# A change to a kernel

A Trainium2 kernel in raw Bass. Each change is traced through the code before it is run; then its result is given, and at the end why.

## The inputs

From the reference program:

~~~python
D_MODEL = 1024
BATCH = 1
SEQ = 1024
DEPTH = 1
HEAD_DIM = 64
N_SWA_HEADS = 8
N_SWA_KV = 2
WINDOW = 128
BLOCK = 128
N_DSA_HEADS = 4
N_IDX_HEADS = 4
IDX_DIM = 64
TOPK_MAX = 256
N_MEM_HEADS = 4
MEM_LEN = 256
N_BRANCH = 3
D_FF = 4 * D_MODEL
ROPE_THETA = 10000.0
EPS = 1e-6
SWA_WIDTH = N_SWA_HEADS * HEAD_DIM
SWA_KV_WIDTH = N_SWA_KV * HEAD_DIM
DSA_WIDTH = N_DSA_HEADS * HEAD_DIM
MEM_WIDTH = N_MEM_HEADS * HEAD_DIM
IN_SPLITS = (SWA_WIDTH, SWA_KV_WIDTH, SWA_KV_WIDTH,
             DSA_WIDTH, HEAD_DIM, HEAD_DIM,
             N_IDX_HEADS * IDX_DIM, IDX_DIM, N_IDX_HEADS,
             MEM_WIDTH, N_BRANCH * D_MODEL)
D_IN = sum(IN_SPLITS)
D_MIX = D_MODEL
D_MLSTM = D_MIX // 2
D_POOL = D_MIX - D_MLSTM
N_MLSTM_HEADS = 4
HEAD_DIM_2 = D_MLSTM // N_MLSTM_HEADS
POOL_WINDOWS = (2, 4, 8, 16)
N_POOL_GROUPS = len(POOL_WINDOWS)
POOL_GROUP_DIM = D_POOL // N_POOL_GROUPS
N_DIRS = 2
N_GATE_COLS = N_DIRS * 2 * N_MLSTM_HEADS
D_FF_2 = 4 * D_MODEL
CHUNK = 128
def setup_inputs(seed=0):
    out = dict(first_inputs(seed))
    for name, value in second_inputs(seed + 1).items():
        if name != "x":
            out[name + "_2"] = value
    return out
def setup_inputs(seed=0):
    import zlib
    import numpy as np
    out = dict(_drawn_inputs(seed))
    spreads = {}
    factors = {'g_mix': 5.251,
     'b_gate': 8.0,
     'sinks': 33.816,
     'g_mem': 8.0,
     'g_mlp': 2.777,
     'b_igate_2': 41.58,
     'g_head_2': 5.01}
    for name, (base, spread) in spreads.items():
        noise = np.random.default_rng([zlib.crc32(name.encode()), seed]).standard_normal(out[name].shape)
        drawn = base * np.exp(spread * noise) if base else spread * noise
        out[name] = __import__('jax').numpy.asarray(drawn.astype(out[name].dtype))
    for name, factor in factors.items():
        out[name] = (out[name] * factor).astype(out[name].dtype)
    return out
~~~

## The kernel

This version passes the check below. Parts that the changes do not touch are left out, as marked.

~~~python
import numpy as np
import concourse.bass as bass
from concourse import mybir
from collections import namedtuple
from contextlib import ExitStack
def build(nc, a, out):
    f32, f32r, i32 = mybir.dt.float32, mybir.dt.float32r, mybir.dt.int32
    ALU = mybir.AluOpType
    ACT = mybir.ActivationFunctionType
    AX = mybir.AxisListType
    ds = bass.ds
    P = 128
    S, D = 1024, 1024
    NT = S // P
    HALF = 512
# ... lines 16 to 31 left out
    xr_d = [nc.dram_tensor(f"residual_scratch{k}", (P, NT, D), f32).ap() for k in range(2)]
# ... lines 33 to 39 left out
    with ctx:
        BASE = (nc.sbuf_base + 31) // 32 * 32
        def at(name, shape, dt, offset):
            return nc.alloc_sbuf_tensor_at(name, shape, dt, offset=BASE + offset)
        CH = 8 * 512 * 4
# ... lines 45 to 50 left out
        SLOT = 32768
        s0, s1, s2, s3 = [SLOT0 + i * SLOT for i in range(4)]
# ... lines 53 to 68 left out
        rst = misc("rst", [P, 3, 10])
# ... lines 70 to 86 left out
        one = misc("one", [P, 1])
# ... lines 88 to 93 left out
        rowv = misc("rowv", [P, D])
# ... lines 95 to 140 left out
        pd = [at(f"dsa_probs{i}", [P, D], f32, s2 + 4096 * i if i < 3 else s3 + 10240) for i in range(4)]
        ptd = [at(f"dsa_probsT{i}", [P, 512], f32, o) for i, o in enumerate(
# ... lines 143 to 150 stand in the diff
        lpart = at("local_part", [P, 8, 512], f32, s3)
        xs = at("xs", [P, NT, D], f32, s0)
        xn = at("xn", [P, NT, D], f32, s1)
        junk1 = at("junk1", [P, D], f32, s1 + 28672)
        junk2 = [at("junk2_first", [P, D], f32, s3), at("junk2_second", [P, D], f32, 2 * CH + 4096)]
        rowf = at("last_gain", [P, D], f32, 2 * CH)
        h2 = [act_pair("h2_0", s2), act_pair("h2_1", s3)]
        wq = {p: (at(f"wq{p}_hi", [P, 4, P], f32r, 2 * CH + 4096 * (p - 1)),
                  at(f"wq{p}_lo", [P, 4, P], f32r, 2 * CH + 4096 * (p - 1) + 2048)) for p in range(1, 8)}
        wt = [at(f"wsum{i}", [P, 4, P], f32, 2 * CH + 28672 + 2048 * i) for i in range(2)]
        ru = [at("unit_raw0", [P, 8, 256], f32, RAW0), at("unit_raw1", [P, 8, 256], f32, 0)]
        hq = {p: (at(f"hq{p}_hi", [P, 4, HALF], f32r, o), at(f"hq{p}_lo", [P, 4, HALF], f32r, o + 8192))
              for p, o in ((1, s2), (2, s2 + 16384), (3, s3), (6, s3 + 16384), (5, s1), (7, s1 + 16384), (4, s0))}
        ft = [at(f"hfull{i}", [P, 4, HALF], f32, 8192 * i) for i in range(4)]
        stg = [at("hidden0", [P, 8, HALF], f32, 8192), at("hidden1", [P, 8, HALF], f32, s0 + 16384)]
        snap = [at(f"part{i}", [P, HALF], f32, 24576 + 2048 * i) for i in range(3)]
        chain_b = at("chain_b", [P, 16, HALF], f32, s2)
        kept_b = [at("kept_b0", [P, 8, HALF], f32, s3), at("kept_b1", [P, 8, HALF], f32, 8192)]
        RING = (s3 + 16384, s1, s1 + 16384)
        ra_hi, ra_lo, rb_hi, rb_lo = [[at(f"ring_{n}{i}", [P, 2, HALF], f32r, o + 4096 * j) for i, o in enumerate(RING)]
                                      for j, n in enumerate(("a_hi", "a_lo", "b_hi", "b_lo"))]
# ... lines 172 to 178 stand in the diff
        PADDED = S + 16
        up = at("up", [P, PADDED], f32, s1 + 16544)
# ... lines 181 to 207 left out
        bank = [ctx.enter_context(nc.psum_tensor(f"bank{i}", [P, 512], f32)) for i in range(8)]
# ... lines 209 to 217 left out
        n_ss, n_v, n_sq, n_xn, n_tr, n_hi, n_lo = [sem("norm_" + n) for n in
# ... lines 219 to 230 left out
        d_sc, d_s, d_mx, d_ex, d_p, d_tr, d_pt, d_pv, d_oh, d_ol = [sem("dsa_" + n) for n in
            ("sc", "s", "mx", "ex", "p", "tr", "pt", "pv", "oh", "ol")]
        sel_done, sel_neg = sem("sel_done"), sem("sel_neg")
        ada_in, ada_s, ada_mm, ada_e, ada_ok = [sem("ada_in0"), sem("ada_in1")], sem("ada_sum"), sem("ada_mm"), sem("ada_e"), sem("ada_ok")
        o_in = sem("o_in")
        row_in, x_gain, x_kept = sem("row_in"), sem("x_gain"), sem("x_kept")
        n_mod = sem("norm_mod")
# ... lines 238 to 258 left out
        Late = namedtuple("Late", "sem base")
        u_in, ho_c, ho_s = [Late(xs_in[0], 80), Late(xs_in[1], 48)], [Late(s, 384) for s in g_out], [Late(s, 64) for s in st_in]
        a_in = [Late(la_in[0], 48), Late(la_in[1], 48), Late(la_in[2], 32), Late(o_in, 128)]
        b_in = [Late(s, 48) for s in x_in]
        xr_out, xr_in = Late(vec_in, 192), Late(mem_in, 16)
        w_s, wq_hi, wq_lo, made, c_add, c_rl, c_sq = [Late(s, 24) for s in (at_sc, at_s, at_mx, at_ex, at_pv, at_oh, at_ol)]
        sn = [Late(s, 24) for s in (at_p, at_tr, at_pt)]
# ... lines 266 to 272 stand in the diff
        def wide(w, row, tiles=4):
            return [w[row + (p // 2) * P:row + (p // 2 + 1) * P, (p % 2) * 512:(p % 2 + 1) * 512]
                    for p in range(2 * tiles)]
        C_PS, C_PD, C_OUT, C_FF = 11, 12, 13, 15
        GG, GP, GO = 28, 76, 124
# ... lines 278 to 285 left out
        C_V, C_G, C_O, C_U, C_K, C_QH, C_OUT2 = 15, 16, 17, 18, 19, 20, 21
        GV, GG2, GOO, GU, GQ, GO2 = 140, 148, 152, 160, 176, 184
        NU = 16
# ... lines 289 to 295 stand in the diff
        WAT = {v: i + 1 for i, v in enumerate(SPLIT)}
        H_READY = {1: 4, 2: 8, 5: 10, 6: 12, 7: 14, 4: 16, 3: 18}
# ... lines 298 to 301 left out
        STEPS = [(p, v) for p in ORDER2 for v in range(8)]
        NS = len(STEPS)
        STEP = {x: i for i, x in enumerate(STEPS)}
        CHAIN_X = (1, 6, 7, 4)
        TARGET = {1: (0, 0), 2: (0, 0), 5: (1, 1), 6: (0, 1), 3: (0, 1), 7: (1, 1), 4: (1, 0)}
        SUMMED = {5: 0, 6: 8, 7: 16, 4: 24}
# ... lines 308 to 313 stand in the diff
            return s - 4 if s < 50 else s - 2
# ... lines 315 to 324 left out
        def b_source(s):
            p, v = STEPS[s]
            if p in (1, 5, 6, 4):
                return chain_b[:, 2 * v:2 * v + 2, :]
            if p == 3:
                return kept_b[v // 4][:, 2 * (v % 4):2 * (v % 4) + 2, :]
            return b_raw[raw_slot(s)][:, :, :]
        def sum_bank(p, j):
            return bank[(0 if p in CHAIN_X else 4) + j]
# ... lines 334 to 342 left out
        def _(sp):
# ... lines 344 to 419 left out
            def hidden_out(k, u, sums):
# ... lines 421 to 426 left out
                sp.dma_start(hid_d[k][t0:t1, u // 2, :, u % 2, :].rearrange("i p t -> p i t"), stg[q][:, t0:t1, :])\
                    .then_inc((ho_s if sums else ho_c)[q].sem, 16)
            def ff_loads(k, raw_after, x0, win, wout):
                units = win.rearrange("(k p) (u f) -> u p k f", p=P, f=256)
                rows = wout.rearrange("(v e g p) n -> v g p e n", e=2, g=2, p=P)
# ... lines 432 to 434 left out
                unit(0)
# ... lines 436 to 442 stand in the diff
                        hidden_out(k, u - 1, False)
                    if u + 2 < NU:
                        sp.wait_ge(wq_lo.sem, wq_lo.base + NP * k + WAT[3, u])
# ... lines 446 to 448 left out
                def a_load(s):
                    p, v = STEPS[s]
                    if s == 0:
                        sp.wait_ge(wq_lo.sem, wq_lo.base + NP * (k + 1))
                    for q in range(2):
                        sp.wait_ge(ho_c[q].sem, ho_c[q].base + 16 * (8 * k + v + 1))
                        sp.wait_ge(ho_s[q].sem, ho_s[q].base + 16 * (8 * k + v + 1))
                    if s >= 4:
                        sp.wait_ge(a_lo.sem, a_lo.base + NS * k + raw_before(s) + 1)
                    sp.dma_start(a_raw[raw_slot(s)][:, :, :], hid_d[k][A_TILE[p], v]).then_inc(a_in[s % 4].sem, 16)
                def b_load(s):
# ... lines 460 to 462 left out
                    if s in (0, 4):
                        sp.wait_ge(made.sem, made.base + NP * k + AT[1 if s == 0 else 2, NU - 1])
                    if s == 8:
                        sp.wait_ge(c_add.sem, c_add.base + 48 * (k + 1))
                    if s in (10, 24):
                        sp.wait_ge(made.sem, made.base + NP * (k + 1))
                    if s >= 4:
                        sp.wait_ge(b_lo.sem, b_lo.base + NS * k + raw_before(s) + 1)
                    o = chain_b[:, 2 * v:2 * v + 2, :] if p == 1 else \
                        kept_b[v // 4][:, 2 * (v % 4):2 * (v % 4) + 2, :] if p == 6 else b_raw[raw_slot(s)][:, :, :]
                    n = 512 if p in (5, 6, 7) else 0
# ... lines 474 to 495 stand in the diff
            for t in range(NT):
                sp.wait_ge(x_gain, t + 1)
                sp.dma_start(x1_d[:, t, :], xs[:, t, :]).then_inc(x_kept, 16)
# ... lines 499 to 549 left out
        def _(pool):
# ... lines 551 to 576 left out
            def store(u):
                kind, b, g = UNITS[u]
                row = 2 * g * P if kind == "swa" else 6 * P
# ... lines 580 to 604 left out
            def split_lo(c, par):
                for p in range(8):
                    pool.wait_ge(w_hi, 8 * c + p + 1)
                    nc.gpsimd.tensor_tensor(W[par][1][:, p, :], raw[:, p % NRAW, :], W[par][0][:, p, :].bitcast(f32),
                                            ALU.subtract).then_inc(w_lo, 1)
# ... lines 610 to 625 left out
            def row(dst, src):
                pool.dma_start(dst[:, :], src.broadcast_to([P, D])).then_inc(row_in, 16)
# ... lines 628 to 683 left out
            def ff_b_sums(k):
                for p in (5, 6, 7, 4):
                    for v in range(8):
# ... lines 687 to 690 left out
                        pool.wait_ge(b_in[s % 4].sem, b_in[s % 4].base + 16 * (B_COUNT[52 + s % 4] * k + B_COUNT[s]))
                        if p != 7:
# ... lines 693 to 699 stand in the diff
                for k in (16, 40):
# ... lines 701 to 715 left out
            pool.wait_ge(x_gain, 8)
# ... lines 717 to 746 left out
            pool.wait_ge(y_sq, 32)
# ... lines 748 to 756 stand in the diff
            def split_hi(c, par, used, pieces=range(8)):
                for p in pieces:
                    act.wait_ge(w_in[p % NRAW], 16 * (2 * c + p // NRAW + 1))
                    if p == 0 and used is not None:
                        act.wait_ge(group_done, used)
                    n = WIDTH.get(c, 512) if isinstance(c, int) else 512
                    A_(W[par][0][:, p, 0:n], raw[:, p % NRAW, 0:n], ACT.Copy).then_inc(w_hi, 1)
            def norm_sums(src, tiles, base, first, n0):
                for j, t in enumerate(tiles):
                    if n0 + j:
                        act.wait_ge(n_ss, n0 + j)
# ... lines 768 to 770 left out
            def norm_hi(n0, groups):
                for n, (dst, gain, w) in enumerate(groups):
                    act.wait_ge(n_tr, n0 + n + 1)
# ... lines 774 to 938 left out
            def unit_hi(k, p, u):
                if p in (1, 2, 4):
                    act.wait_ge(u_in[u % 2].sem, u_in[u % 2].base + 16 * (8 * k + u // 2 + 1))
                else:
                    act.wait_ge(w_s.sem, w_s.base + 64 * k + 4 * u + SUM_AT[p])
                if u:
                    act.wait_ge(made.sem, made.base + NP * k + AT[p, u - 1])
                A_(wq[p][0][:, :, :], unit_operand(p, u), ACT.Copy).then_inc(wq_hi.sem, 1)
# ... lines 947 to 952 left out
            def row_sum(j, t, junk):
                act.wait_ge(n_ss, 10 + 4 * j + t % 4)
                A_(junk[:, :], xs[:, t, :], ACT.Square, accum_out=ss[:, t:t + 1]).then_inc(n_ss, 1)
            def roots(j, h):
                act.wait_ge(n_v, 3 + j)
                A_(rst[:, 0, 4 * h:4 * h + 4], rst[:, 1, 4 * h:4 * h + 4], ACT.Sqrt).then_inc(n_sq, 1)
            def stats(j, h, junk, ready):
                for t in range(4 * h, 4 * h + 4):
                    act.wait_ge(*ready(t))
                    row_sum(j, t, junk)
# ... lines 963 to 972 stand in the diff
                    act.wait_ge(f_tr.sem, f_tr.base + 16 * k + n + 1)
                    o, x = ft[2 * (n // 8) + i // 4][:, kk, :], XB[n % 4][:, :]
# ... lines 975 to 979 left out
                for n in range(8):
                    full(n)
                    act.wait_ge(h_f.sem, h_f.base + 16 * k + n + 1)
                    A_(hq[1 + n // 4][0][:, n % 4, :], ft[n // 4][:, n % 4, :], ACT.Copy).then_inc(h_hi.sem, 1)
# ... lines 984 to 996 left out
            def part_kept(k, u, i):
# ... lines 998 to 1003 left out
                A_(snap_of(u, i), bank[u % 2][:, :], ACT.Copy).then_inc(sn[i].sem, 1)
            def squared(k, u, i):
                x = stage_of(u)[:, i, :]
                if i == T_A12:
                    act.wait_ge(made.sem, made.base + NP * k + AT[4, u])
                    if u >= 2:
                        act.wait_ge(ho_c[(u + 1) % 2].sem, ho_c[(u + 1) % 2].base + 16 * (8 * k + u // 2))
# ... lines 1011 to 1017 left out
                A_(x, x, ACT.Relu).then_inc(f_r.sem, 1)
                act.wait_ge(f_r.sem, f_r.base + c)
                A_(x, x, ACT.Square).then_inc(c_sq.sem, 1)
# ... lines 1021 to 1028 stand in the diff
                        part_kept(k, u, 1)
                    elif p == 7:
                        part_kept(k, u, 2)
                    elif p == 4:
# ... lines 1033 to 1076 stand in the diff
                    A_(x, x, ACT.Identity, scale=amod[:, a0 + k:a0 + k + 1], bias=modc[:, b0 + k:b0 + k + 1])\
# ... lines 1078 to 1092 stand in the diff
            split_hi(C_O, 1, GG2)
            act.wait_ge(x_kept, 16 * 8)
            for n in range(4):
                act.wait_ge(group_done, GG2 + n + 1)
                A_(grow[:, 256 * n:256 * n + 256], bank[n][0:16, 0:256], ACT.Copy).then_inc(group_free, 1)
# ... lines 1098 to 1193 left out
            for n in range(8):
                act.wait_ge(y_v2, n + 1)
                A_(yT[n // 4][0][:, n % 4, :], yv[:, n % 2, :], ACT.Copy).then_inc(y_hi, 1)
            first_unit_hi(1, GO2 + 8)
# ... lines 1198 to 1203 stand in the diff
            count = [0]
            def link(ins):
                count[0] += 1
                ins.then_inc(chain, 1)
                dve.wait_ge(chain, count[0])
            def split_lo(c, par, pieces=range(8)):
                for p in pieces:
                    n = WIDTH.get(c, 512) if isinstance(c, int) else 512
                    dve.wait_ge(w_hi, 8 * c + p + 1)
                    tt(W[par][1][:, p, 0:n], raw[:, p % NRAW, 0:n], W[par][0][:, p, 0:n].bitcast(f32),
                       ALU.subtract).then_inc(w_lo, 1)
# ... lines 1215 to 1522 left out
            def half_rstd(j, h):
                dve.wait_ge(n_ss, 10 + 4 * j + 4)
                norm_rstd(4 * h, 4 * h + 4, 2 + j)
# ... lines 1526 to 1528 left out
            def unit_lo(k, p, u):
                dve.wait_ge(wq_hi.sem, wq_hi.base + NP * k + WAT[p, u])
                tt(wq[p][1][:, :, :], unit_operand(p, u), wq[p][0][:, :, :].bitcast(f32), ALU.subtract).then_inc(wq_lo.sem, 1)
# ... lines 1532 to 1535 left out
            for c in range(2):
# ... lines 1537 to 1540 left out
                for t in range(NT):
# ... lines 1542 to 1549 left out
                    if c == 1:
                        dve.wait_ge(group_free, g + 1)
                        dve.sem_inc(x_add, 1)
# ... lines 1553 to 1557 left out
            def hidden_added(k, u, i):
                x, q = stage_of(u)[:, i, :], 16 * k + u + 1
                p, b, j = {T_A11: (2, 2, 0), T_A22: (7, 3, 2), T_A21: (3, 3, 1)}[i]
                dve.wait_ge(made.sem, made.base + NP * k + AT[p, u])
                dve.wait_ge(sn[j].sem, sn[j].base + q)
                if u >= 2:
                    dve.wait_ge(h_s.sem, h_s.base + 64 * k + 4 * u - 4)
                    if i != T_A21:
# ... lines 1566 to 1575 stand in the diff
                    l = tsc(adac[:, :], x, cact[:, 0:1], None, ALU.mult)
                else:
                    l = stt(adac[:, :], x, cact[:, kk:kk + 1], adac[:, :], ALU.mult, ALU.add)
                l.then_inc(ada_s, 1)
                dve.wait_ge(ada_s, r + 1)
            def ff_setup(k):
                def low(p, i, n, j, w):
                    dve.wait_ge(h_hi.sem, h_hi.base + 18 * k + n + 1)
                    tt(hq[p][1][:, j:j + w, :], ft[i][:, j:j + w, :], hq[p][0][:, j:j + w, :].bitcast(f32), ALU.subtract)\
                        .then_inc(h_lo.sem, 1)
                for n in range(8):
                    low(1 + n // 4, n // 4, n, n % 4, 1)
                dve.wait_ge(h_lo.sem, h_lo.base + 18 * k + 8)
# ... lines 1589 to 1597 left out
                for r in range(2):
                    j = slice(2 * r, 2 * r + 2)
                    tt(ft[0][:, j, :], ft[3][:, j, :], ft[0][:, j, :], ALU.subtract).then_inc(ht_d.sem, 1)
# ... lines 1601 to 1608 left out
            def sum_ready(k, o, j):
                if j < 3:
                    dve.wait_ge(bk_done.sem, bk_done.base + 21 * k + 3 * o + j + 1)
                else:
                    dve.wait_ge(st_done.sem, st_done.base + NS * k + 8 * o + 8)
# ... lines 1614 to 1627 stand in the diff
                    if p == 2 and u:
                        hidden_added(k, u, T_A11)
                    elif p == 7:
                        hidden_added(k, u, T_A22)
# ... lines 1632 to 1711 stand in the diff
                    l = nc.vector.tensor_copy(gsel[:, 2 * i + d, 4 * d:4 * d + 4], ident[0:16, 8 * d + 4 * i:8 * d + 4 * i + 4])
# ... lines 1713 to 1856 left out
            for c in range(2):
                if c == 1:
                    first_unit_lo(1)
                for t in range(NT):
# ... lines 1861 to 1865 left out
                    tt(b, b, rowv[:, 512 * c:512 * c + 512], ALU.mult).then_inc(gt_x, 1)
# ... lines 1867 to 1869 left out
                    dve.sem_inc(group_free, 1)
                    if c == 1 and t == 5:
                        half_rstd(6, 0)
# ... lines 1873 to 1890 stand in the diff
            def product(out, pairs):
# ... lines 1892 to 1897 left out
            def group(g, b, width, pairs, rows=P):
                if not (isinstance(g, int) and g < 4):
                    pe.wait_ge(group_free, g - 3)
                product(bank[b][0:rows, 0:width], pairs).then_inc(group_done, 1)
            def chunk_ready(c):
                pe.wait_ge(w_lo, 8 * (c + 1))
            def transposes(n0, groups, first):
                for n, tiles in enumerate(groups):
                    if n0 + n >= 4:
                        pe.wait_ge(n_lo, n0 + n - 3)
                    if first(n):
                        pe.wait_ge(*first(n))
                    for j, src in enumerate(tiles):
                        l = nc.tensor.transpose(XB[(n0 + n) % 4][:, j * P:(j + 1) * P], src, ident[:, :])
                    l.then_inc(n_tr, 1)
# ... lines 1913 to 2001 left out
            def memory_queries(u):
                n, k0 = u // 4, 2 * (u % 4)
# ... lines 2004 to 2152 left out
            for c in range(2):
                par = (C_OUT + c) % 2
                chunk_ready(C_OUT + c)
                for t in range(NT):
                    if c == 0 and t % 4 == 0:
# ... lines 2158 to 2172 stand in the diff
                    if n % 8 == 0:
                        pe.wait_ge(n_xn, x0 + n // 2 + 4)
# ... lines 2175 to 2183 left out
                for m, (p, u) in enumerate(SEQ):
                    if u == 0:
                        pe.wait_ge(h_lo.sem, h_lo.base + 18 * k + H_READY[p])
                    pe.wait_ge(wq_lo.sem, wq_lo.base + NP * k + WAT[p, u])
# ... lines 2188 to 2198 left out
                    for q in range(4):
                        mm(o, lh[:, q, :], rh[:, q, :], start=(fresh and q == 0), stop=False, skip_group_check=True)
# ... lines 2201 to 2208 stand in the diff
                    pe.wait_ge(b_lo.sem, b_lo.base + NS * k + s + 1)
                    if s == 8 and k == 0:
                        pe.wait_ge(ada_ok, 1)
                    fresh = p in (1, 2, 5)
                    for e in range(2):
                        for j in range(4):
                            if s == 0 and e == 0 and j in (1, 3):
                                if j == 1:
# ... lines 2217 to 2222 stand in the diff
                            end = v == 7 and e == 1
                            mm(o, ra_hi[r][:, e, js], rb_hi[r][:, e, :], start=(fresh and v == 0 and e == 0), stop=False, skip_group_check=True)
                            mm(o, ra_hi[r][:, e, js], rb_lo[r][:, e, :], start=False, stop=False, skip_group_check=True)
                            l = mm(o, ra_lo[r][:, e, js], rb_hi[r][:, e, :], start=False, stop=end, skip_group_check=True)
                            if end and j < 3:
# ... lines 2228 to 2234 stand in the diff
                for n in range(8):
                    f, h = n // 2, n % 2
# ... lines 2237 to 2239 left out
            def by_token(c, g0, width, act_, second_half=None):
                par = c % 2
                chunk_ready(c)
                for t in range(NT):
                    if t == 4 and second_half:
                        second_half()
# ... lines 2246 to 2252 stand in the diff
                group(GG2 + n, n, 256, [((W[0][0][:, k, 0:P], W[0][1][:, k, 0:P]),
                                         (h2[n // 2][0][:, k, q], h2[n // 2][1][:, k, q])) for k in range(8)])
# ... lines 2255 to 2379 left out
~~~

## The check

Each version is built for the chip and then run in the instruction-level simulator with its race detector on. The run must end, and the outputs must be finite and agree with the reference within bounds. A version can fail by a data race, a semaphore race, a deadlock, NaN or inf, wrong values, a read of memory that it has not written, or a refusal by the build. The simulator fills memory that was never written with NaN and refuses most reads of bytes that still belong to an earlier tile.

## Change 1, to the kernel above

~~~diff
--- before.py
+++ after.py
@@ -143,8 +143,8 @@
             (s3, s3 + 2048, s3 + 14336, s3 + 16384, mcur[0] - 4096, mcur[0] - 2048))]
         oT = [act_pair("oT0", s0), act_pair("oT1", s1)]
         ROW0 = mcur[0] - 4096
-        adab = [at(f"ada{i}", [P, 2, 256], f32, ROW0 + 2048 * i) for i in range(2)]
-        adac = at("ada_sum", [P, 256], f32, ROW0 - 1024)
+        adab = [at(f"ada{i}", [P, 512], f32, ROW0 + 2048 * i) for i in range(2)]
+        adac = at("ada_sum", [P, 512], f32, 30720)
         mT = [act_pair("mT0", s2), act_pair("mT1", s3)]
         stage = [at(f"stage{i}", [P, 3, 512], f32, t3 + 6144 * i) for i in range(2)]
         late = at("stage_late", [P, 6, 512], f32, s0 + 20480)
@@ -172,7 +172,6 @@
         a_raw = [at(f"a_raw{i}", [P, 2, HALF], f32, o) for i, o in enumerate((0, 4096, RAW0, RAW0 + 4096))]
         b_raw = [at(f"b_raw{i}", [P, 2, HALF], f32, 24576 + 4096 * i) for i in range(4)]
         xq = at("xn_first", [P, 4, D], f32, 8192)
-        xres = [at("residual0", [P, 4, D], f32, 8192), at("residual1", [P, 4, D], f32, s3)]
         qhT = at("qhT", [P, 4, S], f32, s0)
         khT = at("khT", [P, 4, S], f32, s0 + 16384)
         vx = at("vx", [P, NT, 4, P + 1], f32, s1)
@@ -266,7 +265,7 @@
         h_s, f_tr, h_f, h_hi, h_lo, ht_d, ht_p = [Late(s, 24) for s in (r_ab, r_q, r_tr, r_ev, is_sc, is_r, is_s)]
         a_hi, a_lo, b_hi, b_lo, b_s = [Late(s, 32) for s in (tk_cand, tk_sign, d_s, d_ex, d_p)]
         st_done, bk_done = Late(d_tr, 48), Late(d_pt, 48)
-        ev, x_fin, f_r = Late(d_sc, 16), Late(d_mx, 16), Late(d_pv, 16)
+        ev, f_r = Late(d_sc, 16), Late(d_pv, 16)
         w1 = a["w_in"][0]
         def kpieces(w, col, width):
             return [w[k * P:(k + 1) * P, col:col + width] for k in range(8)]
@@ -289,7 +288,8 @@
         SEQ = [(1, 0)]
         for u in range(NU):
             following = [(1, u + 1)] if u + 1 < NU else []
-            SEQ += [(2, u), (6, u), (5, u), (7, u)] + ([(4, u), (3, u)] + following if u == 0 else following + [(4, u), (3, u)])
+            SEQ += [(2, u)] + ([(5, u), (6, u)] if u == 0 else [(6, u), (5, u)]) + [(7, u)]
+            SEQ += [(4, u), (3, u)] + following if u == 0 else following + [(4, u), (3, u)]
         AT = {v: i + 1 for i, v in enumerate(SEQ)}
         NP = len(SEQ)
         SPLIT = [v for v in SEQ if v[1] == 0] + [(p, u + 1) for p, u in SEQ if u + 1 < NU]
@@ -308,6 +308,15 @@
         B_COUNT = {}
         for s, (p, v) in enumerate(STEPS):
             B_COUNT[s] = B_COUNT.get(s - 4, 0) + (0 if p == 3 else 1)
+        ADA_AT = (0, 1, 1, 1, 2, 1, 1, 1)
+        ADA_OPS = {}
+        for m in range(8, 104):
+            n, j = (m - 8) // 8, m % 8
+            ADA_OPS[m] = [8 * n + sum(ADA_AT[:j]) + i for i in range(ADA_AT[j])]
+        def unit_split_at(p, u):
+            if u:
+                return (p,)
+            return {1: (), 2: (), 5: (), 6: (), 7: (1, 2, 5, 6, 7)}.get(p, (p,))
         def raw_slot(s):
             return s % 4 if s < 48 else s % 2
         def raw_before(s):
@@ -436,7 +445,8 @@
                 for t in range(NT):
                     sp.wait_ge(x_add, x0 + t + 1)
                     sp.dma_start(xr_d[k][:, t, :], xs[:, t, :]).then_inc(xr_out.sem, 16)
-                sp.wait_ge(h_lo.sem, h_lo.base + 18 * k + 18)
+                sp.wait_ge(h_lo.sem, h_lo.base + 18 * k + 12)
+                sp.wait_ge(ht_p.sem, ht_p.base + 4 * k + 4)
                 unit(1)
                 for u in range(NU):
                     if u:
@@ -474,22 +484,18 @@
                     g = 1 if p in (2, 6, 4) else 0
                     sp.dma_start(o, rows[v, g][:, :, n:n + 512]).then_inc(b_in[s % 4].sem, 16)
                 for s in range(NS):
-                    if s == 4:
+                    if s == 6:
                         hidden_out(k, NU - 1, False)
                         hidden_out(k, NU - 1, True)
-                        if k == 0:
-                            sp.wait_ge(made.sem, made.base + NP)
-                            sp.wait_ge(ho_c[1].sem, ho_c[1].base + 16 * 8)
-                            sp.wait_ge(ho_s[1].sem, ho_s[1].base + 16 * 8)
-                            sp.dma_start(xs[:, 0:4, :], xr_d[k][:, 0:4, :]).then_inc(xr_in.sem, 16)
-                            sp.dma_start(xs[:, 4:8, :], xr_d[k][:, 4:8, :]).then_inc(xr_in.sem, 16)
                     a_load(s)
                     b_load(s)
-                    if s == 49 and k:
-                        sp.wait_ge(b_lo.sem, b_lo.base + NS + 48)
-                        for h in range(2):
-                            sp.dma_start(xres[h][:, :, :], xr_d[k][:, 4 * h:4 * h + 4, :])\
-                                .then_inc(xr_in.sem, 16)
+                    if 3 <= s < 11:
+                        if s == 3:
+                            sp.wait_ge(made.sem, made.base + NP * (k + 1))
+                        elif s == 7:
+                            sp.wait_ge(ho_c[1].sem, ho_c[1].base + 16 * 8 * (k + 1))
+                            sp.wait_ge(ho_s[1].sem, ho_s[1].base + 16 * 8 * (k + 1))
+                        sp.dma_start(xs[:, s - 3, :], xr_d[k][:, s - 3, :]).then_inc(xr_in.sem, 16)
             ff_loads(0, C_OUT + 2, 0, a["w_mlp_in"][0], a["w_mlp_out"][0])
             win2 = a["w_in_2"][0]
             load_chunk(C_V, kpieces(win2, 1024, 512))
@@ -693,7 +699,7 @@
                             pool.wait_ge(b_lo.sem, b_lo.base + NS * k + STEP[{5: 1, 6: 5, 4: 6}[p], v] + 1)
                         nc.gpsimd.tensor_tensor(o, x, y, ALU.subtract).then_inc(b_s.sem, 1)
             ff_sums(0)
-            pool.wait_ge(ada_s, 192)
+            pool.wait_ge(ada_s, 96)
             row(rowv, a["g_final"].rearrange("(o n) -> o n", o=1))
             pool.wait_ge(ada_ok, 1)
             with nc.allow_non_contiguous_dma(reason="two rows of the modulation, from columns"):
@@ -748,9 +754,9 @@
             pool.wait_ge(mod_out, 32)
             row(rowv, mod_row(2))
             ff_sums(1)
+            pool.wait_ge(made.sem, made.base + NP * 2)
+            row(rowf, a["g_final_2"].rearrange("(o n) -> o n", o=1))
             ff_b_sums(1)
-            pool.wait_ge(x_fin.sem, x_fin.base + 1)
-            row(rowf, a["g_final_2"].rearrange("(o n) -> o n", o=1))
         @block.scalar
         def _(act):
             A_ = nc.scalar.activation
@@ -963,10 +969,10 @@
                 roots(j, h)
             def ada_load(q):
                 if q >= 2:
-                    act.wait_ge(ada_s, 2 * q - 2)
-                n, kk = q // 4, 2 * (q % 4)
-                act.dma_start(adab[q % 2][:, :, :], a["w_ada_2"][0].rearrange("(k p) n -> p k n", p=P)
-                              [:, kk:kk + 2, n * 256:(n + 1) * 256]).then_inc(ada_in[q % 2], 16)
+                    act.wait_ge(ada_s, q - 1)
+                n, kk = q // 8, q % 8
+                act.dma_start(adab[q % 2][:, :], a["w_ada_2"][0][kk * P:(kk + 1) * P, n * 512:(n + 1) * 512])\
+                    .then_inc(ada_in[q % 2], 16)
             def ff_setup(k):
                 def full(n):
                     i, kk = n % 8, n % 4
@@ -1021,8 +1027,13 @@
             def ff(k):
                 if k == 0:
                     ada_load(0)
+                    ada_load(1)
                 ff_setup(k)
                 for m, (p, u) in enumerate(SEQ):
+                    if k == 0:
+                        for r in ADA_OPS.get(m - 1, ()):
+                            if r + 2 < 96:
+                                ada_load(r + 2)
                     if p == 1 and u:
                         part_kept(k, u, 0)
                     elif p == 6:
@@ -1033,44 +1044,49 @@
                         if u in (0, NU - 1):
                             squared(k, u, T_A22)
                         squared(k, u, T_A12)
-                    if k == 0 and m < 95:
-                        ada_load(m + 1)
                     if u + 1 < NU:
-                        unit_hi(k, p, u + 1)
+                        for p_ in unit_split_at(p, u):
+                            unit_hi(k, p_, u + 1)
                     if p == 6:
                         squared(k, u, T_A11)
                     elif p == 1 and u >= 2:
                         squared(k, u - 1, T_A22)
                     elif p == 2 and u:
                         squared(k, u - 1, T_A21)
+                    if u == NU - 1 and p in (7, 4):
+                        step_hi(k, 0 if p == 7 else 1)
                 squared(k, NU - 1, T_A21)
-                for s, (p, v) in enumerate(STEPS):
-                    if s < 3:
-                        act.wait_ge(made.sem, made.base + NP * k + AT[(6, 5, 7)[s], NU - 1])
-                    else:
-                        act.wait_ge(st_done.sem, st_done.base + NS * k + s - 2)
-                    act.wait_ge(a_in[s % 4].sem, a_in[s % 4].base + 16 * (14 * k + s // 4 + 1))
-                    A_(ra_hi[s % 3][:, :, :], a_raw[raw_slot(s)][:, :, :], ACT.Copy).then_inc(a_hi.sem, 1)
-                    if p in SUMMED:
-                        act.wait_ge(b_s.sem, b_s.base + 32 * k + SUMMED[p] + v + 1)
-                    else:
-                        act.wait_ge(b_in[s % 4].sem, b_in[s % 4].base + 16 * (B_COUNT[52 + s % 4] * k + B_COUNT[s]))
-                    A_(rb_hi[s % 3][:, :, :], b_source(s), ACT.Copy).then_inc(b_hi.sem, 1)
-                    if s >= 49 and s < 53 and not k:
-                        if s == 49:
-                            act.wait_ge(b_lo.sem, b_lo.base + 48)
-                            act.wait_ge(ev.sem, ev.base + 20)
-                        row_sum(2, s - 49, junk2[0])
-                        if s == 52:
-                            roots(2, 0)
-                if k:
-                    stats(8, 0, junk2[1], lambda t: (x_fin.sem, x_fin.base + t + 1))
-                    stats(9, 1, junk2[1], lambda t: (x_fin.sem, x_fin.base + t + 1))
+                for s in range(2, NS):
+                    step_hi(k, s)
+                    if 42 <= s < 46:
+                        if s == 42:
+                            act.wait_ge(ev.sem, ev.base + 28 * k + 20)
+                        row_sum(8 if k else 2, s - 42, junk2[1])
+                        if s == 45:
+                            roots(8 if k else 2, 0)
+                    if 48 <= s < 52 and not k:
+                        act.wait_ge(x_gain, s - 47)
+                        row_sum(3, s - 48, junk2[0])
+                        if s == 51:
+                            roots(3, 0)
+            def step_hi(k, s):
+                p, v = STEPS[s]
+                if s < 3:
+                    act.wait_ge(made.sem, made.base + NP * k + AT[(6, 5, 7)[s], NU - 1])
+                else:
+                    act.wait_ge(st_done.sem, st_done.base + NS * k + s - 2)
+                act.wait_ge(a_in[s % 4].sem, a_in[s % 4].base + 16 * (14 * k + s // 4 + 1))
+                A_(ra_hi[s % 3][:, :, :], a_raw[raw_slot(s)][:, :, :], ACT.Copy).then_inc(a_hi.sem, 1)
+                if p in SUMMED:
+                    act.wait_ge(b_s.sem, b_s.base + 32 * k + SUMMED[p] + v + 1)
+                else:
+                    act.wait_ge(b_in[s % 4].sem, b_in[s % 4].base + 16 * (B_COUNT[52 + s % 4] * k + B_COUNT[s]))
+                A_(rb_hi[s % 3][:, :, :], b_source(s), ACT.Copy).then_inc(b_hi.sem, 1)
             for h in range(2):
                 stats(h, h, junk1, lambda t: (x_add, 1 + t))
             ff(0)
-            def norm_mod_hi(n0, m0, a0, b0, half):
-                for n in range(8 * half, 8 * half + 8):
+            def norm_mod_hi(n0, m0, a0, b0, tiles):
+                for n in tiles:
                     h, k = n // 8, n % 8
                     x = XB[(n0 + n) % 4][:, :]
                     act.wait_ge(n_tr, n0 + n + 1)
@@ -1078,15 +1094,17 @@
                         .then_inc(n_mod, 1)
                     act.wait_ge(n_mod, m0 + n + 1)
                     A_(h2[h][0][:, k, :], x, ACT.Copy).then_inc(n_hi, 1)
-            stats(3, 0, junk2[0], lambda t: (x_gain, t + 1))
+            act.wait_ge(b_lo.sem, b_lo.base + NS)
+            norm_mod_hi(24, 0, 0, 0, range(4))
+            split_hi(C_V, 1, GO + 16, range(4))
+            norm_mod_hi(24, 0, 0, 0, range(4, 8))
+            split_hi(C_V, 1, GO + 16, range(4, 8))
             stats(4, 1, junk2[0], lambda t: (ev.sem, ev.base + 21 + t))
-            split_hi(C_V, 1, GO + 16)
-            norm_mod_hi(24, 0, 0, 0, 0)
             stats(5, 1, junk2[0], lambda t: (x_gain, t + 1))
             qscale = float(np.float32(P ** -0.5))
             for n in range(8):
                 if n == 4:
-                    norm_mod_hi(24, 0, 0, 0, 1)
+                    norm_mod_hi(24, 0, 0, 0, range(8, 16))
                     split_hi(C_G, 0, GV)
                 act.wait_ge(group_done, GV + n + 1)
                 A_(vx[:, n, :, 0:P], bank[n % 4][:, :].rearrange("p (h e) -> p h e", e=P), ACT.Copy).then_inc(group_free, 1)
@@ -1198,6 +1216,10 @@
             for h in range(2):
                 stats(6 + h, h, junk1, lambda t: (x_add, 16 + 1 + t))
             ff(1)
+            stats(9, 1, junk2[1], lambda t: (ev.sem, ev.base + 28 + 21 + t))
+            act.wait_ge(ada_ok, 2)
+            for t in range(4, 8):
+                A_(xs[:, t, :], xs[:, t, :], ACT.Copy, scale=rst[:, 0, t:t + 1]).then_inc(n_mod, 1)
         @block.vector
         def _(dve):
             tt, tsc, stt = nc.vector.tensor_tensor, nc.vector.tensor_scalar, nc.vector.scalar_tensor_tensor
@@ -1566,10 +1588,9 @@
                         dve.wait_ge(ho_c[(u + 1) % 2].sem, ho_c[(u + 1) % 2].base + 16 * (8 * k + u // 2))
                 tt(x, bank[b][:, :], snap_of(u, j), ALU.add).then_inc(c_add.sem, 1)
             def modulation(r):
-                n, kk, q = r // 8, r % 8, r // 2
-                x = adab[q % 2][:, kk % 2, :]
-                if kk % 2 == 0:
-                    dve.wait_ge(ada_in[q % 2], 16 * (q // 2 + 1))
+                n, kk = r // 8, r % 8
+                x = adab[r % 2][:, :]
+                dve.wait_ge(ada_in[r % 2], 16 * (r // 2 + 1))
                 if kk == 0:
                     if n:
                         dve.wait_ge(ada_mm, n)
@@ -1614,14 +1635,13 @@
             def evict(k, o, j):
                 p = ORDER2[o]
                 h, n = TARGET[p]
-                x = xs[:, 4 * h + j, 512 * n:512 * n + 512]
+                x, b = xs[:, 4 * h + j, 512 * n:512 * n + 512], sum_bank(p, j)[:, :]
                 sum_ready(k, o, j)
-                if p in (2, 3, 7) or not k:
-                    if o:
-                        dve.wait_ge(ev.sem, ev.base + 28 * k + 4 * o - 4 + j + 1)
-                    tt(x, x, sum_bank(p, j)[:, :], ALU.add).then_inc(ev.sem, 1)
-                else:
-                    nc.vector.tensor_copy(x, sum_bank(p, j)[:, :]).then_inc(ev.sem, 1)
+                if k:
+                    link(tt(b, b, rowv[:, 512 * n:512 * n + 512], ALU.mult))
+                if o:
+                    dve.wait_ge(ev.sem, ev.base + 28 * k + 4 * o - 4 + j + 1)
+                tt(x, x, b, ALU.add).then_inc(ev.sem, 1)
             def ff(k, beside):
                 ff_setup(k)
                 for m, (p, u) in enumerate(SEQ):
@@ -1632,80 +1652,76 @@
                     elif p == 3:
                         hidden_added(k, u, T_A21)
                     if u + 1 < NU:
-                        unit_lo(k, p, u + 1)
-                    if k == 0 and m < 96:
-                        modulation(2 * m)
-                        modulation(2 * m + 1)
+                        for p_ in unit_split_at(p, u):
+                            unit_lo(k, p_, u + 1)
+                    if k == 0:
+                        for r in ADA_OPS.get(m, ()):
+                            modulation(r)
+                    if u == NU - 1 and p in (7, 4):
+                        step_lo(k, 0 if p == 7 else 1)
                 if k == 0:
-                    dve.wait_ge(ada_mm, 24)
+                    dve.wait_ge(ada_mm, 12)
                     tt(modc[:, :], bank[4][:, 0:48], cols[:, c_ada:c_ada + 48], ALU.add).then_inc(ada_ok, 1)
                     dve.wait_ge(ada_ok, 1)
                     for i, (g, sc) in enumerate(((c_gmix2, 8), (c_gffn2, 32))):
                         link(tsc(amod[:, 8 * i:8 * i + 8], modc[:, sc:sc + 8], 1.0, None, ALU.add))
                         link(tt(amod[:, 8 * i:8 * i + 8], amod[:, 8 * i:8 * i + 8], cols[:, g:g + 8], ALU.mult))
-                for s, (p, v) in enumerate(STEPS):
-                    r = s % 3
-                    dve.wait_ge(a_hi.sem, a_hi.base + NS * k + s + 1)
-                    tt(ra_lo[r][:, :, :], a_raw[raw_slot(s)][:, :, :], ra_hi[r][:, :, :].bitcast(f32), ALU.subtract)\
-                        .then_inc(a_lo.sem, 1)
-                    dve.wait_ge(b_hi.sem, b_hi.base + NS * k + s + 1)
-                    tt(rb_lo[r][:, :, :], b_source(s), rb_hi[r][:, :, :].bitcast(f32), ALU.subtract).then_inc(b_lo.sem, 1)
-                    if s >= 8 and v == 1:
-                        if s == 9 and not k:
-                            dve.wait_ge(xr_in.sem, xr_in.base + 32)
+                for s in range(2, NS):
+                    step_lo(k, s)
+                    if s >= 8 and s % 8 == 1:
+                        if s in (9, 25):
+                            dve.wait_ge(xr_in.sem, xr_in.base + 128 * k + (64 if s == 9 else 128))
+                        if s == 9 and k:
+                            dve.wait_ge(row_in, 16 * 3)
                         for j in range(4):
                             evict(k, s // 8 - 1, j)
-                    if s >= 50:
-                        beside(s)
+                    beside(s)
+            def step_lo(k, s):
+                r = s % 3
+                dve.wait_ge(a_hi.sem, a_hi.base + NS * k + s + 1)
+                tt(ra_lo[r][:, :, :], a_raw[raw_slot(s)][:, :, :], ra_hi[r][:, :, :].bitcast(f32), ALU.subtract)\
+                    .then_inc(a_lo.sem, 1)
+                dve.wait_ge(b_hi.sem, b_hi.base + NS * k + s + 1)
+                tt(rb_lo[r][:, :, :], b_source(s), rb_hi[r][:, :, :].bitcast(f32), ALU.subtract).then_inc(b_lo.sem, 1)
             def norm_first_half(s):
-                if s == 52:
+                if s == 46:
                     half_rstd(2, 0)
                     dve.wait_ge(row_in, 16)
-                for t in {53: (0,), 54: (1, 2), 55: (3,)}.get(s, ()):
-                    gained(t, 0, rowv)
-            def scaled(x, y, res, fin):
-                link(tt(x, y, rowv[:, 0:512] if fin == 2 else rowv[:, 512:1024] if fin == 1 else rowv[:, :], ALU.mult))
-                l = tt(x, x, res, ALU.add)
-                if fin == 1:
-                    link(l)
-                else:
-                    l.then_inc(x_fin.sem, 1)
-            def residual_first_half(s):
-                n = s - 50
-                if n == 0:
-                    dve.wait_ge(xr_in.sem, xr_in.base + 64)
-                    dve.wait_ge(row_in, 16 * 3)
-                    dve.wait_ge(ev.sem, ev.base + 28 + 24)
-                if n < 4:
-                    scaled(xs[:, n, :], xs[:, n, :], xres[0][:, n, :], 0)
-                else:
-                    for t in (2 * (n - 4), 2 * (n - 4) + 1):
-                        x = xs[:, 4 + t, 512:1024]
-                        scaled(x, x, xres[1][:, t, 512:1024], 1)
+                if s in (46, 47, 48, 50):
+                    gained({46: 0, 47: 1, 48: 2, 50: 3}[s], 0, rowv)
+                if s == 52:
+                    half_rstd(3, 0)
+                for t in {52: (0, 1), 53: (2, 3)}.get(s, ()):
+                    tsc(xq[:, t, :], xs[:, t, :], rst[:, 0, t:t + 1], None, ALU.mult).then_inc(n_xn, 1)
+            def last_first_half(s):
+                if s == 46:
+                    half_rstd(8, 0)
+                    dve.wait_ge(row_in, 16 * 4)
+                if s in (46, 47, 48, 50):
+                    gained({46: 0, 47: 1, 48: 2, 50: 3}[s], 8, rowf)
             def gained(t, g0, gain):
                 link(tsc(xs[:, t, :], xs[:, t, :], rst[:, 0, t:t + 1], None, ALU.mult))
                 tt(xs[:, t, :], xs[:, t, :], gain[:, :], ALU.mult).then_inc(x_gain, 1)
                 dve.wait_ge(x_gain, g0 + t + 1)
-            ff(0, norm_first_half)
-            for j in range(4):
-                evict(0, 6, j)
-            def norm_mod_lo(n0, half):
-                for n in range(8 * half, 8 * half + 8):
+            def norm_mod_lo(n0, tiles):
+                for n in tiles:
                     h, k = n // 8, n % 8
                     dve.wait_ge(n_hi, n0 + n + 1)
                     tt(h2[h][1][:, k, :], XB[(n0 + n) % 4][:, :], h2[h][0][:, k, :].bitcast(f32), ALU.subtract)\
                         .then_inc(n_lo, 1)
-            half_rstd(3, 0)
-            for t in range(4):
-                tsc(xq[:, t, :], xs[:, t, :], rst[:, 0, t:t + 1], None, ALU.mult).then_inc(n_xn, 1)
+            ff(0, norm_first_half)
+            norm_mod_lo(24, range(4))
+            split_lo(C_V, 1, range(4))
+            norm_mod_lo(24, range(4, 8))
+            for j in range(4):
+                evict(0, 6, j)
+            split_lo(C_V, 1, range(4, 8))
             half_rstd(4, 1)
-            split_lo(C_V, 1)
-            norm_mod_lo(24, 0)
             for t in range(4, 8):
                 gained(t, 0, rowv)
             half_rstd(5, 1)
             half_rows(1)
-            norm_mod_lo(24, 1)
+            norm_mod_lo(24, range(8, 16))
             link(nc.vector.memset(gsel[:, :, :], 0.0))
             for i in range(2):
                 for d in range(2):
@@ -1873,18 +1889,14 @@
                         half_rows(0)
             half_rstd(7, 1)
             half_rows(1)
-            ff(1, residual_first_half)
+            ff(1, last_first_half)
             for j in range(4):
-                x = xs[:, 4 + j, 0:512]
-                sum_ready(1, 6, j)
-                scaled(x, sum_bank(4, j)[:, :], xres[1][:, j, 0:512], 2)
-            half_rstd(8, 0)
-            dve.wait_ge(row_in, 16 * 4)
-            for t in range(4):
-                gained(t, 8, rowf)
+                evict(1, 6, j)
             half_rstd(9, 1)
+            dve.sem_inc(ada_ok, 1)
             for t in range(4, 8):
-                gained(t, 8, rowf)
+                dve.wait_ge(n_mod, 16 + t - 3)
+                tt(xs[:, t, :], xs[:, t, :], rowf[:, :], ALU.mult).then_inc(x_gain, 1)
         @block.tensor
         def _(pe):
             mm = nc.tensor.matmul
@@ -2158,15 +2170,17 @@
                         pe.wait_ge(st_lo, 8 * (t // 4 + 1))
                     g = GO + 8 * c + t
                     group(g, g % 4, 512, [(tok(mT, k, t), (W[par][0][:, k, :], W[par][1][:, k, :])) for k in range(8)])
-            def norm_transposes(n0, x0, h):
-                rows = xn[:, 4:8] if h else xq[:, 0:4]
-                transposes(n0 + 8 * h, [[rows[:, j, k * P:(k + 1) * P] for j in range(4)] for k in range(8)],
-                           lambda n: (n_xn, x0 + 4 * (h + 1)) if n == 0 else None)
-                pe.wait_ge(n_lo, n0 + 8 * h + 8)
+            def second_half_transposes():
+                transposes(32, [[xn[:, 4 + j, k * P:(k + 1) * P] for j in range(4)] for k in range(8)],
+                           lambda n: (n_xn, 26) if n == 0 else None)
+                pe.wait_ge(n_lo, 40)
+            def first_half_transposes(k0):
+                transposes(24 + k0, [[xq[:, j, k * P:(k + 1) * P] for j in range(4)] for k in range(k0, k0 + 4)],
+                           lambda n: (n_xn, 22) if n == 0 else None)
             def modulation(n):
                 pe.wait_ge(ada_s, 8 * n + 8)
-                for e in range(2):
-                    l = mm(bank[4][:, 2 * n + e:2 * n + e + 1], adac[:, e * P:(e + 1) * P], one[:, :], start=True, stop=True)
+                for e in range(4):
+                    l = mm(bank[4][:, 4 * n + e:4 * n + e + 1], adac[:, e * P:(e + 1) * P], one[:, :], start=True, stop=True)
                 l.then_inc(ada_mm, 1)
             def ff(k, x0, g1):
                 for n in range(16):
@@ -2201,8 +2215,8 @@
                         mm(o, lh[:, q, :], rl[:, q, :], start=False, stop=False, skip_group_check=True)
                         l = mm(o, ll[:, q, :], rh[:, q, :], start=False, stop=(q == 3), skip_group_check=True)
                     l.then_inc(made.sem, 1)
-                    if k == 0 and m % 4 == 0 and 4 <= m <= 96:
-                        modulation(m // 4 - 1)
+                    if k == 0 and m % 8 == 1 and m >= 17:
+                        modulation((m - 17) // 8)
                 for s, (p, v) in enumerate(STEPS):
                     oi, r = s // 8, s % 3
                     pe.wait_ge(a_lo.sem, a_lo.base + NS * k + s + 1)
@@ -2217,6 +2231,8 @@
                                     pe.wait_ge(c_rl.sem, c_rl.base + 16 * (k + 1))
                                 else:
                                     pe.wait_ge(c_add.sem, c_add.base + 48 * (k + 1))
+                            if k == 0 and s >= 54 and j == 0 and e == s - 54:
+                                first_half_transposes(4 * e)
                             if v == 0 and e == 0 and oi >= 2:
                                 pe.wait_ge(ev.sem, ev.base + 28 * k + 4 * {5: 1, 6: 0, 3: 2, 7: 3, 4: 5}[p] + j + 1)
                             o, js = sum_bank(p, j)[:, :], slice(j * P, (j + 1) * P)
@@ -2228,7 +2244,7 @@
                                 l.then_inc(bk_done.sem, 1)
                     l.then_inc(st_done.sem, 1)
             ff(0, 10, GO + 16)
-            norm_transposes(24, 18, 0)
+            pe.wait_ge(n_lo, 32)
             def transposed(c, g0, behind=lambda n: None):
                 par = c % 2
                 chunk_ready(c)
@@ -2246,7 +2262,7 @@
                     group(g0 + t, t % 4, width, [(tok(act_, k, t), (W[par][0][:, k, 0:width], W[par][1][:, k, 0:width]))
                                                  for k in range(8)])
             pe.wait_ge(ev.sem, ev.base + 28)
-            by_token(C_V, GV, 512, h2, lambda: norm_transposes(24, 18, 1))
+            by_token(C_V, GV, 512, h2, second_half_transposes)
             chunk_ready(C_G)
             for n in range(4):
                 q = slice((n % 2) * 256, (n % 2) * 256 + 256)
~~~

### Trace

1. The hunks in order.
- Allocations: `adab` becomes two [P,512] buffers at ROW0 and ROW0+2048. `adac` becomes [P,512] at 30720. `xres` goes.
- Semaphores: `x_fin` goes.
- SEQ: for u = 0 product 5 now precedes 6.
- New helpers: ADA_AT, ADA_OPS, `unit_split_at`.
- SP: unit(1) waits h_lo 12 and ht_p 4 instead of h_lo 18. The last `hidden_out` moves to s == 6. Eight residual tile loads go into `xs` at s = 3..10, on xr_in.
- Pool: ada_s 96. `rowf` is loaded after made 2·NP, before `ff_b_sums(1)`.
- ACT: `ada_load` is reshaped, `step_hi` 0 and 1 move into the unit loop, and `row_sum` into `junk2[1]` runs at s = 42..45. C_V splits are interleaved with norm_mod, and the last rows are scaled on ACT.
- DVE: `modulation` follows ADA_OPS, `evict` multiplies by `rowv` in PSUM when k = 1, `step_lo` and `last_first_half` are new, and `norm_first_half` and the tail are rewritten.
- PE: four columns of bank 4 per modulation, and the first-half transposes run inside steps 54 and 55.

2. Do the split counts still match WAT? SPLIT after the u = 0 entries is (p,1) for p = 1,2,5,6,7,4,3. `unit_split_at` at u = 0 emits nothing for 1,2,5,6, then (1,2,5,6,7) at 7, then 4, then 3. The order is the same. For u ≥ 1 each entry emits itself. The total is 7 + 15·7 = 112 = NP. How lines 947 to 952 order the first seven splits is left out.

3. ADA_OPS: m = 8 gives [], 9 [0], 10 [1], 11 [2], 12 [3,4], 13 [5], 14 [6], 15 [7]; m = 103 gives [95]. Load q waits ada_s q−1, which is modulation q−2, the last reader of that buffer. ACT at m issues loads for the ops of m−1, so load 2 at m = 10 needs only DVE's m = 9. `ada_in[r % 2]` at 16·(r//2+1) never has two loads of one parity outstanding.

4. PE modulation runs at m = 17, 25, ..., 105, n = 0..11, and waits ada_s 8 at m = 17, reached by DVE at m = 15. DVE's r = 8 sits at m = 17 and waits ada_mm 1, which PE gives after product 17; the `hidden_added` calls of earlier trips and `unit_lo` of that trip come before it, so no cycle forms. Columns 4n+e cover 0..47, and the final wait is ada_mm 12.

5. Whose bytes are 30720..32768? `snap` ends at 30720. `ft[3]` spans 24576..32768 but belongs to `ff_setup`, ahead of m = 9. `b_raw[1]` spans 28672..32768; its first load is s = 9, behind b_lo of step 5, which DVE issues after its ada_mm 12 wait. No overlap in time there.

6. Can steps 0 and 1 inside the loop hang? `step_hi(k,0)` at (7,15) waits made of (6,15) and a_in of load 0. SP reaches `a_load(0)` after the outs of u = 14, whose `squared` calls sit at or before (2,15). `a_load(6)` has v = 6 and needs counts of 7; v = 7 needs 8, and `hidden_out(15)` comes at s == 6. No cycle is found.

7. Residual loads: tiles 0..3 land on s0..s0+16384, the bytes of `hq[4]`, after made NP(k+1). Tiles 4..7 land on `stg[1]`, after ho_c[1] and ho_s[1] reach 8(k+1). Space is ordered. The wait is another matter: DVE at s = 9 takes `xr_in.base + 128*k + 64`, while SP issues tile 4 at s = 7 on the same semaphore with no wait on `xr_in` between. The Trainium skill's DMA page states that with several DMAs in flight on one semaphore, a later one's early engine increments can fill the count of an earlier one. That wait alone does not prove four tiles landed. This is a possible semaphore race.

8. `row_in`: `rowf` is now issued after made 2·NP, while DVE waits 48 for the third row only at s = 9 of k = 1. The removed `x_fin` wait used to separate them. The same kind of doubt applies, though lines left out may order the third row.

9. Where does `rowf` lie? CH = 8·512·4 = 16384, so 2·CH = 32768, giving 32768..36864. `b_raw[2]` is 24576+8192 = 32768..36864. These are the same bytes. Before, x_fin placed the load after step 50, where `raw_slot` returns s % 2 and slot 2 is idle. Now it follows made 2·NP, and `b_load(10)` waits that same made plus b_lo. Nothing orders Pool's DMA against SP's DMA into slot 2. Later slot-2 loads also overwrite `rowf`, which `last_first_half` reads at s = 46.

10. Does k = 0 meet something similar earlier? `junk2[1]` is at 2·CH+4096 = 36864..40960, and `b_raw[3]` is 24576+12288 = 36864..40960. The same bytes again. ACT writes `junk2[1]` in `row_sum` after steps 42, 43, 44 and 45.

11. Is slot 3 live then? The eviction map {5:1, 6:0, 3:2, 7:3, 4:5} with the two bank groups gives products 1,2,5,6,3,7,4. Steps 40..47 are product 7. `b_source` sends product 7 to `b_raw[raw_slot(s)]`, and raw_slot(43) = 3. `b_load(43)` needs only b_lo of step 39, so it may be in flight or landed when ACT, after `step_hi(42)`, squares `xs` tile 0 into 36864..40960.

12. Does any wait separate them? ACT takes ev 20 and the n_ss wait of `row_sum`. ev 20 concerns the evictions of products up to index 4. SP has no wait on n_ss. Pool's subtraction for step 43 (b_s) does not wait on it either. ACT's write is therefore unordered with SP's load and Pool's use. If the load and Pool's subtraction came first, `step_hi(43)` reads squares instead of weight sums. The four junk writes continue past `b_load(47)`, which waits b_lo 44.

13. Remaining places: k = 1 `evict` multiplies bank by `rowv` in PSUM through `link`, with one PSUM input each time and fp32 output, which is legal. In the tail ACT scales rows after ada_ok 2, and n_mod 16+1..16+4 matches `16 + t - 3`. PE's transposes at s = 54 and 55 wait n_xn 22, which `norm_first_half` gives at s = 52 and 53 ahead of them.

14. Ranking: the junk write over `b_raw[3]` at k = 0, steps 42 to 45, exists on every schedule, and `rowf` over `b_raw[2]` repeats it in k = 1. The partial xr_in wait comes earlier but only possibly bites. The forecast is a data race on the raw weight ring.

Verdict before the run: it fails with a data race (chance of passing: 4 in 100).

### Result

The version failed with a data race.

~~~text
RaceCondition: Single-core race (core 0)
WRITE(junk2_second_173) without proper synchronization with prior op WRITE(b_raw3_242) that updates x_in3 to 192, but this WRITE only waited on x_in3 >= 176. The prior op is SDMA packets on HWDGE queue of SP (qSPDynamicHW) engines 0,1,2,3,4,5,6,7,8,9,10,11,12,13,14,15 (#320 on engine 0).
Prior Instruction I-1121 :  SP DMACopy wait:S[dsa_ex]>=72 out=[dt.float32@b_raw3_242_set:[[1024, 128], [512, 2], [1, 512]]] in=[dt.float32@in_w_mlp_out_set+1573376:[[1024, 128], [262144, 2], [1, 512]]] queue=qSPDynamicHW mode=Copy oob_is_err=True cce_op=AluOpType.bypass single_packet=False ant_dge_precooked=True  update:S[x_in3]+=16
Current Instruction I-6080 : ACT Activation wait:S[norm_sums]>=18 out=[dt.float32@junk2_second_173_set:[[1024, 128], [1, 1024]], dt.float32@ss_56_set:[[10, 128], [1, 1]]] in=[dt.float32@xs_169_set:[[8192, 128], [1, 1024]], 0, 1, 0] func=ActivationFunctionType.Square  update:S[norm_sums]++1
~~~

## Trying a fix

Steps 10 to 12 found it: I-6080, the ACT square into `junk2_second`, waits `x_in3` 176, while I-1121's SP load into `b_raw3` raises it to 192. `s3` is free by step 42. `rowf` (step 9) and premature `roots` need mending too; `xr_in` (step 7) gets a wait as a precaution.

~~~diff
--- before.py
+++ after.py
@@ -496,4 +496,5 @@
                             sp.wait_ge(ho_c[1].sem, ho_c[1].base + 16 * 8 * (k + 1))
                             sp.wait_ge(ho_s[1].sem, ho_s[1].base + 16 * 8 * (k + 1))
+                            sp.wait_ge(xr_in.sem, xr_in.base + 128 * k + 64)
                         sp.dma_start(xs[:, s - 3, :], xr_d[k][:, s - 3, :]).then_inc(xr_in.sem, 16)
             ff_loads(0, C_OUT + 2, 0, a["w_mlp_in"][0], a["w_mlp_out"][0])
@@ -690,4 +691,7 @@
             def ff_b_sums(k):
                 for p in (5, 6, 7, 4):
+                    if p == 4 and k:
+                        pool.wait_ge(b_lo.sem, b_lo.base + NS * k + 47)
+                        row(rowf, a["g_final_2"].rearrange("(o n) -> o n", o=1))
                     for v in range(8):
                         s = STEP[p, v]
@@ -755,6 +759,4 @@
             row(rowv, mod_row(2))
             ff_sums(1)
-            pool.wait_ge(made.sem, made.base + NP * 2)
-            row(rowf, a["g_final_2"].rearrange("(o n) -> o n", o=1))
             ff_b_sums(1)
         @block.scalar
@@ -1062,12 +1064,12 @@
                         if s == 42:
                             act.wait_ge(ev.sem, ev.base + 28 * k + 20)
-                        row_sum(8 if k else 2, s - 42, junk2[1])
-                        if s == 45:
-                            roots(8 if k else 2, 0)
+                        row_sum(8 if k else 2, s - 42, junk2[0])
+                    if s == 46:
+                        roots(8 if k else 2, 0)
                     if 48 <= s < 52 and not k:
                         act.wait_ge(x_gain, s - 47)
                         row_sum(3, s - 48, junk2[0])
-                        if s == 51:
-                            roots(3, 0)
+                    if s == 52 and not k:
+                        roots(3, 0)
             def step_hi(k, s):
                 p, v = STEPS[s]
~~~

The junk moves to `s3`, the v = 0 part of `kept_b0`, likely last read by Pool's step 40 subtraction, which ACT has awaited. `rowf` follows step 46, the last use of ring slot 2, and the third row's wait. SP separates the two `xr_in` groups. `roots` now follows `step_hi(46)` and `step_hi(52)`, which DVE needs before its `half_rstd`; otherwise a likely deadlock was hidden. Left-out Pool operands and the new tail remain risks. Chance of passing: 72 in 100.

The patched version gave wrong values.

~~~text
output 0 (1, 1024, 1024): relative error 8.823e-01 (under 2e-2 is asked for); farthest at (0, 152, 790): -19.62650489807129 for -0.9185101985931396
~~~

### A second try, on top of the first

The first try removed the race, and the wrong values it hid now show: output 0 has relative error 8.823e-01. In `ff`, PE starts fresh sums only for products 1, 2 and 5. By `sum_bank`, products 6, 7 and 4 add to product 1 in banks 0 to 3, and 3 adds to 5 in banks 4 to 7. The change's line `link(tt(b, b, rowv[...], ALU.mult))` scales these live sums in PSUM when k = 1. After product 1 a bank holds P1·g; product 6 makes it P1·g + P6, and the next eviction scales P1 again. The old code only read the banks. A repair must keep them unscaled: put the scaled copy in SBUF. `wsum0`, unused in the printed step phase, has 2048 bytes.

~~~diff
--- before.py
+++ after.py
@@ -159,4 +159,5 @@
                   at(f"wq{p}_lo", [P, 4, P], f32r, 2 * CH + 4096 * (p - 1) + 2048)) for p in range(1, 8)}
         wt = [at(f"wsum{i}", [P, 4, P], f32, 2 * CH + 28672 + 2048 * i) for i in range(2)]
+        scaled_sum = at("scaled_sum", [P, 512], f32, 2 * CH + 28672)
         ru = [at("unit_raw0", [P, 8, 256], f32, RAW0), at("unit_raw1", [P, 8, 256], f32, 0)]
         hq = {p: (at(f"hq{p}_hi", [P, 4, HALF], f32r, o), at(f"hq{p}_lo", [P, 4, HALF], f32r, o + 8192))
@@ -1641,5 +1642,7 @@
                 sum_ready(k, o, j)
                 if k:
-                    link(tt(b, b, rowv[:, 512 * n:512 * n + 512], ALU.mult))
+                    dve.wait_ge(ev.sem, ev.base + 28 * k + 4 * o + j)
+                    link(tt(scaled_sum[:, :], b, rowv[:, 512 * n:512 * n + 512], ALU.mult))
+                    b = scaled_sum[:, :]
                 if o:
                     dve.wait_ge(ev.sem, ev.base + 28 * k + 4 * o - 4 + j + 1)
~~~

PSUM keeps the raw running sums, so each k = 1 eviction adds its sum times the gain once, as the change intended. The `ev` wait orders each rewrite after the previous read, and `link` orders the read after the write; all earlier increments come from DVE itself, so no deadlock arises. The `wsum0` bytes are idle after the products in the printed code, but a left-out tile there, or another value fault, could still fail it. Chance of passing: 82 in 100.

The patched version passed the check.

The pass confirms that the race and the doubled scaling are gone; the patched version was not run on a chip. It cures both. In the first try, "`I-6080` ... waits `x_in3` 176" is inexact: its printed wait is norm_sums 18. That `s3` is free and `roots` came too early are guesses at left-out lines; those hunks and the `xr_in` wait were not tested alone. The early `rowf` load is given up, and one `scaled_sum` serializes the k = 1 evictions.

## Why change 1 failed

The rule for the race: a scratch write must be ordered against every DMA write to the same bytes and against the reads of what was loaded, either after them or before the load; here that takes a wait that covers them, or a wait in front of the load. ACT takes that order for the load of step 43 only in `step_hi(k, 43)`, through Pool's `b_s`, which is after its first square. Before the change, `row_sum` inside the loop used `junk2[0]` from s == 49, and `junk2[1]` was used only after the loop. A chip would be exposed too: the Trainium skill's DMA page makes the full completion increment the only proof of landing.

The rule for the wrong values: the skill's PSUM page says that VectorE writes do not touch the `has_written` bits, and that a matmul without `first_mm` adds to whatever data stands where the bit is set. A bank scaled in place therefore becomes the start of the next product's sum in that bank where that product does not start fresh, as 6, 7, 4 and 3 do not. Before the change, evictions only read the banks, and the gain was applied once to each finished sum, with the result written to `xs`.

The trace in hindsight. The forecast was right, and steps 10 to 12 decided it. Step 9's `rowf` overlap is real. In the patched version its load follows step 46, which also closes step 8's doubt, since DVE has by then passed its wait for 48 at s = 9. Step 7's `xr_in` doubt is covered by SP's new wait for 64 before tile 4; change 1's run had passed DVE's wait at s = 9 of k = 0 without a report.

Step 13 checked the legality of the PSUM multiply and not what PE adds to the bank afterwards; the second run showed that fault. It also missed that ACT's `roots` at s == 45 and 51 precede `step_hi` 46 and 52, while DVE calls `half_rstd` after `step_lo` 46 and 52. That is likely a deadlock (`norm_rstd` is left out, and no run tested it). If so, step 13 is wrong that `norm_first_half` gives n_xn 22 at s = 52 and 53: DVE would never get that far. Step 12's claim about SP rests partly on left-out `b_load` lines.

To carry over. When work moves earlier into a loop, compare its scratch bytes with every ring slot that may still be loaded or read at that step. Check also that an engine does not wait for another's reply ahead of a step which that other engine needs before it can reply, and that a PSUM bank scaled in place is not accumulated into later.
